# A change to a kernel

A Trainium2 kernel in raw Bass. Each change is traced through the code before it is run; then its result is given, and at the end why.

## The inputs

From the reference program:

~~~python
D_MODEL = 1024
BATCH = 1
SEQ = 512
DEPTH = 2
N_A_LAYERS = DEPTH // 2
N_B_LAYERS = DEPTH - N_A_LAYERS
A_HEADS = 16
A_HEAD_DIM = D_MODEL // A_HEADS
A_QKV_WIDTH = 3 * A_HEADS * A_HEAD_DIM
Q_BLOCK = 128
B_GROUPS = ((128, 1), (512, 4), (2048, 16))
B_N_GROUPS = len(B_GROUPS)
B_HEADS_PER_GROUP = 8
B_HEAD_DIM = 64
B_WINDOW_STEPS = 128
B_Q_WIDTH = B_N_GROUPS * B_HEADS_PER_GROUP * B_HEAD_DIM
B_OUT_WIDTH = B_HEADS_PER_GROUP * B_HEAD_DIM
B_KV_WIDTH = 2 * B_Q_WIDTH
ALIBI_TOTAL_HEADS = B_N_GROUPS * B_HEADS_PER_GROUP
D_FF = 2816
CONV_WIDTH = 3
RMS_EPS = 1e-6
CHUNK = 64
N_EVEN = (DEPTH + 1) // 2
N_ODD = DEPTH // 2
EPS = 1e-6
ROPE_THETA = 10000.0
GM_GROUPS = 4
GM_GROUP_DIM = 128
GM_WIDTH = GM_GROUPS * GM_GROUP_DIM
GM_BLOCK = 128
MLA_HEADS = 8
MLA_Q_RANK = 384
MLA_KV_RANK = 256
MLA_NOPE = 64
MLA_ROPE = 32
MLA_V = 64
MLA_QK = MLA_NOPE + MLA_ROPE
ATTN_BLOCK = 128
EVEN_IN = 2 * GM_WIDTH + MLA_Q_RANK + MLA_KV_RANK + MLA_ROPE
RET_HEADS = 4
def setup_inputs(seed=0):
    out = dict(first_inputs(seed))
    for name, value in second_inputs(seed + 1).items():
        if name != "x":
            out[name + "_2"] = value
    return out
def setup_inputs(seed=0):
    import zlib
    import numpy as np
    out = dict(_drawn_inputs(seed))
    spreads = {}
    factors = {'mla_q_a_norm_2': 4.993,
     'mla_kv_a_norm_2': 3.434,
     'mla_q_norm_2': 4.904,
     'mla_k_norm_2': 5.011,
     'gm_v_norm_2': 3.221,
     'gm_b_s_2': 2.843,
     'ret_out_norm_2': 3.09}
    for name, (base, spread) in spreads.items():
        noise = np.random.default_rng([zlib.crc32(name.encode()), seed]).standard_normal(out[name].shape)
        drawn = base * np.exp(spread * noise) if base else spread * noise
        out[name] = __import__('jax').numpy.asarray(drawn.astype(out[name].dtype))
    for name, factor in factors.items():
        out[name] = (out[name] * factor).astype(out[name].dtype)
    return out
~~~

## The kernel

This version passes the check below. Parts that the changes do not touch are left out, as marked.

~~~python
from contextlib import ExitStack
import numpy as np
import concourse.bass as bass
from concourse import mybir
F32 = mybir.dt.float32
F32R = mybir.dt.float32r
BF16 = mybir.dt.bfloat16
U16 = mybir.dt.uint16
ALU = mybir.AluOpType
ACT = mybir.ActivationFunctionType
AX = mybir.AxisListType.X
S = 512
# ... lines 13 to 18 left out
NSQ = 2
# ... lines 20 to 51 left out
def stages():
    out = []
    def add(*a):
# ... lines 55 to 86 left out
    def __init__(self, sem, step=1):
        self.sem, self.step, self.n, self.value, self.known = sem, step, 0, {}, False
# ... lines 89 to 100 left out
class Queue:
    def __init__(self, e):
        self.e, self.met = e, {}
    def wait_ge(self, sem, value):
        if value > self.met.get(id(sem), 0):
            self.met[id(sem)] = value
            self.e.wait_ge(sem, value)
# ... lines 108 to 112 left out
class Tiles:
    def __init__(self, nc):
        self.nc = nc
    def sb(self, scope, name, shape, dt=F32):
        return scope.enter_context(self.nc.sbuf_tensor("m_" + name, shape, dt))
# ... lines 118 to 121 left out
        self.n, self.par, self.h, self.segs = n, par, h, segs
        self.width = sum(s["n"] for s in segs)
class Unit:
    def __init__(self, n, p, part, parts, jobs, g=0):
        self.n, self.p, self.part, self.jobs, self.g = n, p, part, jobs, g
        self.first, self.final = part == 0, part == parts - 1
def causal_units(pairs):
    units, nj = [], 0
    for p in range(pairs):
        for part, qbs in enumerate([(0, 1), (2,), (3,)]):
            jobs = []
            for par in range(2):
# ... lines 134 to 138 left out
                jobs.append(Job(nj, par, 2 * p + par, segs))
                nj += 1
            units.append(Unit(len(units), p, part, 3, jobs))
    return units
# ... lines 143 to 149 stand in the diff
                for par in range(2):
                    segs, c0 = [], 0
                    for b in blks:
                        lo = max(0, b - 1) if g == 0 else b
# ... lines 154 to 156 left out
                    jobs.append(Job(nj, par, 2 * p + par, segs))
                    nj += 1
                units.append(Unit(len(units), p, part, len(lots), jobs, g))
# ... lines 160 to 171 left out
def build(nc, a):
    ST, NCH = stages()
    ctx = ExitStack()
    with ctx:
        tl = Tiles(nc)
        sb, ring = tl.sb, tl.ring
        def sem(name, step=1):
            s = Signal(ctx.enter_context(nc.semaphore(name)), step)
            signals.append(s)
            return s
        signals = []
        ps = [ctx.enter_context(nc.psum_tensor(f"ps{i}", [128, 512], F32)) for i in range(8)]
# ... lines 184 to 188 left out
        ident = sb(ctx, "ident", [128, 128])
        identb = sb(ctx, "identb", [128, 128], BF16)
# ... lines 191 to 193 left out
        diag = sb(ctx, "diag", [128, S])
        sqs = ring(ctx, "sq", NSQ, [128, S])
# ... lines 196 to 220 left out
        with ExitStack() as c:
            B_q = sb(c, "B_q", [128, 12, S])
# ... lines 223 to 225 left out
            B_top = sb(c, "B_top", [128, 4, 3, 8])
            B_rcr = sb(c, "B_rcr", [128, 16])
            with ExitStack() as c2:
                B_k = sb(c2, "B_k", [128, 12, S])
                B_bias = sb(c2, "B_bias", [128, 2, 512])
                B_P = ring(c2, "B_P", 6, [128, S])
# ... lines 232 to 239 stand in the diff
            E_k = sb(c, "E_k", [128, 8, S])
            E_v = sb(c, "E_v", [128, 4, 512])
            E_r3 = sb(c, "E_r3", [128, S], BF16)
            E_sel = sb(c, "E_sel", [128, 16, 128], BF16)
# ... lines 244 to 276 left out
        A_units, B_units, E_units = causal_units(8), dilated_units(), causal_units(4)
# ... lines 278 to 289 left out
        def bank(*key):
            return ps[bank_of.get(key, 0)]
        d_cf, d_id, d_idb, d_mk = (sem(f"d_{n}", 16) for n in ("cf", "id", "idb", "mk"))
# ... lines 293 to 305 stand in the diff
        s_lo, s_xlo, s_x, s_col, s_diag = (sem(f"s_{n}") for n in ("lo", "xlo", "x", "col", "diag"))
        s_ev, s_step, s_tap, s_gated, s_alo, s_olo, s_ones, s_acc = (
            sem(f"s_{n}") for n in ("ev", "step", "tap", "gated", "alo", "olo", "ones", "acc"))
        s_top, s_inv, s_prob, s_vpt, s_bout = (sem(f"s_{n}") for n in ("top", "inv", "prob", "vpt", "bout"))
        s_psq, s_zero, s_rot, s_hsum, s_kpe = (sem(f"s_{n}") for n in ("psq", "zero", "rot", "hsum", "kpe"))
        def tensor_program(e):
            q = Queue(e)
            free = [(s_ones.sem, 0)] * 8
            taken = {}
            def take(kind, *key):
                ids = dict(main=(0, 1, 2, 3, 4, 5), side=(6, 7), turn=(4, 5), score=(0, 1, 2, 3), out=(6, 7),
                           osc=(0, 1), opv=(2, 3, 4, 5))[kind]
                n = taken[kind] = taken.get(kind, -1) + 1
                bank_of[key] = b = ids[n % len(ids)]
                return b
# ... lines 321 to 327 left out
            def project(s, half, ready, evacuated, hooks={}):
                at = s.first
                for g in s.groups:
                    own = {m: take("main", s.key, m) for m in g}
                    for k in range(s.K):
                        for m in g:
                            w, o = weights(at // CT), at % CT * 128
                            q.wait_ge(*ready(k))
                            if k == 0:
                                q.wait_ge(*free[own[m]])
                            i = mm3(ps[own[m]][:, :], w[:, 0, o:o + 128], w[:, 1, o:o + 128], half(k, 0), half(k, 1),
                                    k == 0, k == s.K - 1)
                            ends = [("chunk", at // CT)] if at % CT == CT - 1 else []
                            if k == s.K - 1:
                                ends.append((s.key, m))
                                free[own[m]] = evacuated(m)
                            if g is s.groups[-1] and m == g[-1]:
                                ends.append((s.key, "k", k))
                            if ends:
                                i.then_inc(*s_mm(*ends))
                            at += 1
                            for hook in hooks.get(at - s.first, ()):
                                hook()
# ... lines 351 to 394 left out
            def xhalf(k, i):
# ... lines 396 to 400 left out
            def attention(pre, units, spec):
# ... lines 402 to 425 left out
                def turn(u):
                    for j in u.jobs:
                        b = take("turn", pre, "turn", j.n)
                        q.wait_ge(*(s_exp if pre == "B" else s_prob)[pre, j.n])
                        q.wait_ge(*free[b])
                        for o in range(0, j.width, 128):
                            i = e.transpose(ps[b][:, o:o + 128], P[j.n % 6][:, o:o + 128], ident[:, :])
                        i.then_inc(*s_turn((pre, j.n)))
                        free[b] = copied(j)[pre, j.n]
                def weighted(u):
# ... lines 436 to 439 left out
                    if u.first:
                        q.wait_ge(*free[b])
                    q.wait_ge(*spec["vready"])
                    lists = [[(j, s["c0"] + 128 * i, kb, s, i == 0, i == len(s["kbs"]) - 1) for s in j.segs
                              for i, kb in enumerate(s["kbs"])] for j in u.jobs]
                    for n in range(max(len(l) for l in lists)):
                        for l in lists:
                            if n < len(l):
                                j, c0, kb, s, first, final = l[n]
                                q.wait_ge(*copied(j)[pre, j.n])
                                i = e.matmul(ps[b][64 * j.par:64 * j.par + 64, spec["to"](u, s)],
                                             spec["v"](u, j, kb), PT[j.n % 4][:, c0:c0 + 128], start=first, stop=final)
                    i.then_inc(*s_pv((pre, u.n)))
                    if u.final:
# ... lines 454 to 466 stand in the diff
            def in_order(u, s):
                return slice(s["oc"], s["oc"] + 128)
            q.wait_ge(*s_ones["ones"])
            project(ST["ain"], xhalf, lambda k: s_xlo["mix0", k],
                    lambda m: s_step["forget", 0] if m == 24 else s_ev["ain", m],
                    {24: [xstat("mix0")], 32: [row("mix0")]})
            project_rows(ST["av"], xhalf, lambda k: s_xlo["mix0", k], lambda ci, tb: s_aev["av", ci, tb])
# ... lines 474 to 496 left out
            q.wait_ge(*free[b])
            q.wait_ge(*s_rowc["mix1"])
            for n in range(4):
                i = e.matmul(ps[b][:, n:n + 1], rb("mix1")[0:1, n:S:4], ones[0:1, 0:1], start=True, stop=True)
            i.then_inc(*s_tok("tok"))
            free[b] = s_aev["tok"]
            project_rows(ST["bv"], xhalf, lambda k: s_xlo["kvn", k], lambda ci, tb: s_aev["bv", ci, tb],
                         lambda ci: ci > 0)
            def B_tile(u):
                return 4 * u.g + u.p
            def B_tokens(u, s):
                return slice(s["oc"], s["oc"] + 128) if u.g == 0 else slice(s["qb"], S, 4)
# ... lines 509 to 515 stand in the diff
                                    ident[:, :])
                i.then_inc(*s_stats(p))
                free[b] = s_soft["rows", p]
            def B_back(p, kind):
                b = take(kind, "back", p)
                q.wait_ge(*free[b])
                q.wait_ge(*s_soft["rows", p])
                for n in range(4):
# ... lines 524 to 558 stand in the diff
                q=lambda u, j, s: B_q[64 * j.par:64 * j.par + 64, B_tile(u), 128 * s["qb"]:128 * s["qb"] + 128],
                k=lambda u, j, s: B_k[64 * j.par:64 * j.par + 64, B_tile(u), 128 * s["kbs"][0]:128 * s["kbs"][-1] + 128],
# ... lines 561 to 570 stand in the diff
            project(ST["ei"], xhalf, lambda k: s_xlo["fm", k], lambda m: s_ev["ei", m], hooks)
            project_rows(ST["eg"], xhalf, lambda k: s_xlo["fm", k], lambda ci, tb: s_aev["eg", ci, tb])
            b = take("side", "sums")
            counted = {"n": 0}
            def sums(tile, h, squared):
                def hook():
                    n = counted["n"]
                    counted["n"] += 1
                    b = bank_of["sums",]
                    if n == 0:
                        q.wait_ge(*free[b])
# ... lines 582 to 584 left out
                    e.matmul(ps[b][0:16, :], E_oneh[0:96, h, :], tile[0:96, :], start=n == 0, stop=n == 15,
                             skip_group_check=True).then_inc(*s_sums(h))
# ... lines 587 to 596 left out
            for g in range(4):
                b = take("main", "gate", g)
                q.wait_ge(*free[b])
                q.wait_ge(*s_zero["wt"])
# ... lines 601 to 604 left out
                i.then_inc(*s_gate(g))
# ... lines 606 to 608 left out
            def E_scale(h):
                for name in ("q", "k"):
                    b = take("turn", "scale", name, h)
                    q.wait_ge(*free[b])
# ... lines 613 to 678 left out
        def vector_program(e):
# ... lines 680 to 743 left out
            def out_projection(s, nm, gain, before):
                half = len(s.chunks) // 2
# ... lines 746 to 761 left out
            def attention(pre, units, spec):
# ... lines 763 to 768 left out
                def tops(u):
                    for j in u.jobs:
# ... lines 771 to 776 left out
                        for si, s in enumerate(j.segs):
                            sc = bank(pre, "score", j.n)[:, s["c0"]:s["c0"] + s["n"]]
                            if pre == "B":
                                q.wait_ge(*spec["biased"](u))
                                i = e.tensor_tensor_reduce(
                                    out=P[j.n % 6][:, s["c0"]:s["c0"] + s["n"]], in0=sc, in1=spec["bias"](u, j, s),
                                    scale=-1.0, scalar=3.0e38, op0=ALU.add, op1=ALU.min, accum_out=mx[:, si:si + 1])
                            else:
                                i = e.reduce_max(mx[:, si:si + 1], sc, AX, negate=True)
                        i.then_inc(*s_top((pre, j.n)))
                def turned(u):
                    j = u.jobs[1]
                    q.wait_ge(*s_turn[pre, j.n])
                    if j.n >= 4:
                        q.wait_ge(*s_pv[pre, (j.n - 4) // 2])
                    e.tensor_copy(spec["PT"][j.n % 4][:, 0:j.width],
                                  bank(pre, "turn", j.n)[:, 0:j.width]).then_inc(*s_vpt((pre, j.n)))
                def normalized(u):
                    for j in u.jobs:
                        ns = len(j.segs)
                        q.wait_ge(*s_exp[pre, j.n])
                        e.reciprocal(stt[j.n % 6][:, 12:12 + ns], columns(j)[0]).then_inc(*s_inv((pre, j.n)))
                    for j in u.jobs:
                        ns, p, st = len(j.segs), P[j.n % 6], stt[j.n % 6]
                        q.wait_ge(*s_inv[pre, j.n])
                        if ns == 4:
                            pv = p[:, :].rearrange("p (s n) -> p s n", s=4)
                            i = e.tensor_tensor(
                                pv, pv, st[:, 12:16].rearrange("p (s o) -> p s o", o=1).broadcast_to([128, 4, 128]), ALU.mult)
                        else:
                            for si, s in enumerate(j.segs):
                                c = slice(s["c0"], s["c0"] + s["n"])
                                i = e.tensor_scalar(p[:, c], p[:, c], st[:, 12 + si:13 + si], None, ALU.mult)
# ... lines 810 to 822 stand in the diff
            def nothing(u):
                pass
            def out_split(pre):
                def out(u):
                    p = u.p if pre == "A" else 4 + u.p
                    q.wait_ge(*s_ohi[pre, u.p])
                    e.tensor_tensor(xs[:, p, 1, :], bank(pre, "out", u.n)[:, :], xs[:, p, 0, :].bitcast(F32),
                                    ALU.subtract).then_inc(*s_olo((pre, u.p)))
# ... lines 831 to 842 left out
            for k in range(1, 8):
# ... lines 844 to 846 left out
                e.tensor_tensor(qsum[:, :], qsum[:, :], first_squares[k - 1][:, :], ALU.add).then_inc(*s_acc(("mix0", k)))
            factors("mix0", rc("mix0"))
            def forget(g):
                z, s1, s2, s3 = A_cw
                q.wait_ge(*s_mm["ain", 24])
                q.wait_ge(*s_rowc["mix0"])
                e.tensor_tensor(z[:, :], bank("ain", 24)[0:16, :], rb("mix0")[0:16, :], ALU.mult).then_inc(*s_step(("forget", 0)))
                q.wait_ge(*s_step["forget", 0])
                e.tensor_scalar(z[:, :], z[:, :], col("bf", 0, 0, 16), None, ALU.add).then_inc(*s_step(("forget", 1)))
            def forget_sum():
# ... lines 857 to 860 left out
                q.wait_ge(*s_soft["forget"])
                done(e.tensor_scalar(z[:, :], z[:, :], 0.0, None, ALU.min), 2)
                done(e.tensor_tensor(z[:, :], s1[:, :], z[:, :], ALU.subtract), 3)
                q.wait_ge(*s_zero["A"])
# ... lines 865 to 963 left out
            def bq(g):
                for m in g:
                    q.wait_ge(*s_mm["bq", m])
# ... lines 967 to 972 left out
            def bk(g):
                for m in g:
                    q.wait_ge(*s_mm["bk", m])
# ... lines 976 to 986 left out
            def chained(p, n, i):
                i.then_inc(*s_step(("lse", p, n)))
                q.wait_ge(*s_step["lse", p, n])
            def B_below(p):
                h = slice(2 * p, 2 * p + 2)
                top = B_top[:, :, 0, h]
                q.wait_ge(*s_soft["nat", p])
                chained(p, "top", e.tensor_reduce(top, B_nat[:, :, :, 1, h].rearrange("p n g h -> p n h g"), AX, ALU.min))
                e.tensor_tensor(B_share[:, :, :, h], B_nat[:, :, :, 1, h],
                                B_top[:, :, 0:1, h].broadcast_to([128, 4, 3, 2]),
                                ALU.subtract).then_inc(*s_step(("lse", p, "below")))
# ... lines 998 to 1026 stand in the diff
                                ALU.subtract).then_inc(*s_xlo(("bmix", p)))
            def B_out(u):
                t = 4 * u.g + u.p
                if u.g:
                    q.wait_ge(*s_pv["B", u.n])
# ... lines 1032 to 1047 stand in the diff
                if u.g == 0:
                    return B_bias[:, j.par, 256 - s["n"]:256]
                return B_bias[:, j.par, 128 + 128 * u.g:256 + 128 * u.g]
# ... lines 1051 to 1060 stand in the diff
            def column(n, i):
                i.then_inc(*s_col(("both", n)))
                q.wait_ge(*s_col["both", n])
            def two_norms():
# ... lines 1065 to 1068 left out
                e.tensor_tensor(r2[:, 4:8], r2[:, 0:4], bank("stat", "m2_0")[:, 0:4], ALU.mult).then_inc(*s_col(("both", 1)))
# ... lines 1070 to 1073 left out
            def x_final(k):
                q.wait_ge(*s_rowc["fm"])
                q.wait_ge(*s_sq["m2_0", k])
                e.scalar_tensor_tensor(out=x[:, k, :], in0=x[:, k, :], scalar=col("fin", k), in1=rb("fm")[:, :],
                                       op0=ALU.mult, op1=ALU.mult).then_inc(*s_x(("fin", k)))
# ... lines 1079 to 1087 left out
            def scaled(m, t):
                q.wait_ge(*s_mm["ei", m])
                q.wait_ge(*s_rowc["m2_0"])
                return e.tensor_tensor(t[:, :], bank("ei", m)[:, :], R[:, :], ALU.mult)
            def ei(g):
                for m in g:
                    if m < 5:
                        t = E_t[m % 2]
                        if m >= 2:
                            q.wait_ge(*s_xlo["cs", m - 2])
# ... lines 1098 to 1100 left out
                        e.scalar_tensor_tensor(out=E_cs[:, m, 1, :], in0=t[:, :],
                                               scalar=col("qa", m) if m < 3 else col("kva", m - 3),
                                               in1=E_cs[:, m, 0, :].bitcast(F32), op0=ALU.mult,
                                               op1=ALU.subtract).then_inc(*s_xlo(("cs", m)))
# ... lines 1105 to 1174 left out
            def piece(i, n):
                i.then_inc(*s_step(("pieces", n)))
                q.wait_ge(*s_step["pieces", n])
# ... lines 1178 to 1213 left out
                    e.scalar_tensor_tensor(out=t[0:96, h, :], in0=bank("scale", name, h)[0:96, :],
                                           scalar=col("gq1" if name == "q" else "gk1", 0, 0, 96), in1=t[0:96, h, :],
                                           op0=ALU.mult, op1=ALU.mult).then_inc(*s_step(("scale", name, h)))
# ... lines 1217 to 1288 left out
        def scalar_program(e):
# ... lines 1290 to 1358 left out
            def out_projection(s, nm):
                half = len(s.chunks) // 2
# ... lines 1361 to 1371 left out
            def attention(pre, units, spec):
                P, PT, stt = spec["P"], spec["PT"], spec["st"]
                def exps(u):
                    for j in u.jobs:
                        ns, p, st = len(j.segs), P[j.n % 6], stt[j.n % 6]
                        total, top = spec["keep"](j) if pre == "B" else (st[:, 8:8 + ns], st[:, 4:4 + ns])
                        q.wait_ge(*s_top[pre, j.n])
# ... lines 1379 to 1381 left out
                        for si, s in enumerate(j.segs):
                            c = slice(s["c0"], s["c0"] + s["n"])
                            i = e.activation(p[:, c], of[:, c], ACT.Exp, bias=top[:, si:si + 1],
                                             scale=-1.0 if pre == "B" else 1.0, accum_out=total[:, si:si + 1])
                        i.then_inc(*s_exp((pre, j.n)))
                def turned(u):
                    for j in u.jobs[:1] if pre == "B" else u.jobs:
                        q.wait_ge(*s_turn[pre, j.n])
                        if j.n >= 4:
                            q.wait_ge(*s_pv[pre, (j.n - 4) // 2])
                        e.activation(PT[j.n % 4][:, 0:j.width], bank(pre, "turn", j.n)[:, 0:j.width],
# ... lines 1393 to 1405 stand in the diff
                    p = u.p if pre == "A" else 4 + u.p
                    e.activation(xs[:, p, 0, :], bank(pre, "out", u.n)[:, :], ACT.Copy).then_inc(*s_ohi((pre, u.p)))
                return out
# ... lines 1409 to 1415 left out
            def ain(g):
                if g[0] == 24:
                    z, s1, s2, s3 = A_cw
                    q.wait_ge(*s_step["forget", 1])
                    e.activation(s1[:, :], z[:, :], ACT.Abs).then_inc(*s_soft(("forget", 0)))
                    q.wait_ge(*s_soft["forget", 0])
                    e.activation(s1[:, :], s1[:, :], ACT.Exp, scale=-1.0).then_inc(*s_soft(("forget", 1)))
                    q.wait_ge(*s_soft["forget", 1])
                    q.wait_ge(*s_ones["ones"])
                    e.activation(s1[:, :], s1[:, :], ACT.Ln, bias=ones[0:16, 0:1]).then_inc(*s_soft("forget"))
            def rows_out(s, dest, scale, ready):
                def evacuate(g):
                    ci = s.groups.index(g)
                    for tb in range(4):
                        q.wait_ge(*s_mm[s.key, ci, tb])
                        q.wait_ge(*ready(ci))
                        e.activation(dest[:, tb, 512 * ci:512 * ci + 512], bank(s.key, ci, tb)[:, :], ACT.Copy,
                                     scale=scale(ci)[:, tb:tb + 1]).then_inc(*s_aev((s.key, ci, tb)))
# ... lines 1434 to 1438 left out
            def ffn_conv(n, key, nxt, gain):
                act, us, ts, vs = F_act[n], F_u[n], F_t[n], F_v[n]
                made = []
                for h in range(2):
                    up, dn = ST[f"{key}.up{h}"], ST[f"{key}.dn{h}"]
                    def high(j, up=up, h=h):
                        q.wait_ge(*s_gated[up.key, j])
                        if h:
                            q.wait_ge(*s_mm[f"{key}.dn0", 7])
                        e.activation(act[:, j, 0, :], vs[j % 2][:, :], ACT.Copy).then_inc(*s_ahi((up.key, j)))
                    def evacuate(g, up=up, high=high):
# ... lines 1450 to 1452 left out
                        for i, m in enumerate(g):
                            q.wait_ge(*s_ev[up.key, m])
                            e.activation(ts[(2 * j + i) % 4][:, :], us[(2 * j + i) % 4][:, 2:S + 2], ACT.Identity,
                                         scale=col(f"cw{n}", 3 * m + 2), bias=col(f"cb{n}", m)).then_inc(*s_conv((up.key, m)))
# ... lines 1457 to 1465 left out
            def ffn_gated(n, key, nxt, gain):
                act, ts, vs = F_act[n], F_t[n], F_v[n]
                for h in range(2):
                    up, dn = ST[f"{key}.up{h}"], ST[f"{key}.dn{h}"]
                    def high(j, up=up, h=h):
                        q.wait_ge(*s_gated[up.key, j])
                        if h:
                            q.wait_ge(*s_mm[f"{key}.dn0", 7])
                        e.activation(act[:, j, 0, :], vs[j % 2][:, :], ACT.Copy).then_inc(*s_ahi((up.key, j)))
# ... lines 1475 to 1495 left out
            def B_rows_out(p):
                q.wait_ge(*s_stats[p])
                if p:
                    q.wait_ge(*s_back[p - 1])
                e.activation(B_rows[0:32, :], bank("stats", p)[0:32, :], ACT.Copy).then_inc(*s_soft(("rows", p)))
# ... lines 1501 to 1507 stand in the diff
            def B_shares(p):
# ... lines 1509 to 1533 stand in the diff
                if u.g == 0:
                    e.activation(B_q[:, u.p, :], bank("B", "out", u.n)[:, :], ACT.Copy).then_inc(*s_ohi(("B", u.p)))
            over(ST["bq"], bq)
            over(ST["bk"], nothing)
            q.wait_ge(*s_tok["tok"])
            e.activation(B_rcr[:, 0:4], bank("tok")[:, 0:4], ACT.Copy).then_inc(*s_aev("tok"))
# ... lines 1540 to 1546 stand in the diff
            hi(ST["ei"].chunks[0] + 3)
            xnorms()
            def ei(g):
                for m in g:
                    if m < 5:
# ... lines 1552 to 1554 left out
                        e.activation(E_cs[:, m, 0, :], t[:, :], ACT.Copy, scale=col(nm, k)).then_inc(*s_xhi(("cs", m)))
# ... lines 1556 to 1567 left out
                    else:
                        q.wait_ge(*s_ev["ei", m])
                        e.activation(E_u[:, m - 6, :], E_t[m % 2][:, :], ACT.Gelu_apprx_tanh).then_inc(*s_soft(("u", m - 6)))
                        if m == 6:
                            row("kva", E_rb[1])
            def eg(g):
                for tb in range(4):
                    q.wait_ge(*s_mm["eg", 0, tb])
                    q.wait_ge(*s_col["both"])
                    e.activation(E_v[:, tb, :], bank("eg", 0, tb)[:, :], ACT.Gelu_apprx_tanh,
                                 scale=rc("m2_0")[:, tb:tb + 1]).then_inc(*s_aev(("eg", 0, tb)))
            def ek(g):
# ... lines 1580 to 1582 left out
                if m >= 2:
                    q.wait_ge(*s_sums[8 + m - 2])
# ... lines 1585 to 1628 left out
            def og(n):
                s = ST[f"og{n}"]
                def evacuate(g):
# ... lines 1632 to 1643 left out
                    if n:
                        q.wait_ge(*s_mm["oo0", 7])
                    e.activation(O_go[:, k, 0, :], t[:, :], ACT.Copy).then_inc(*s_ahi((s.key, k)))
# ... lines 1647 to 1652 left out
        def gpsimd_program(e):
            q = Queue(e)
            def load(out, src, d, event):
                e.dma_start(out, src).then_inc(*d(event))
# ... lines 1657 to 1663 left out
            load(A_sel[:, :, :].bitcast(U16), a["sel"], d_sel, "sel")
            e.memset(A_c3[:, :], 0.0)
            e.memset(A_onr[:, :], 1.0).then_inc(*s_zero("A"))
            def margins(n, after):
                q.wait_ge(*after)
                for u in F_u[n]:
                    i = e.memset(u[:, 0:2], 0.0)
                i.then_inc(*s_zero(("F", n)))
            margins(0, s_mm["aout", 7])
# ... lines 1673 to 1688 stand in the diff
            load(E_sel[:, :, :].bitcast(U16), a["sel"], d_selE, "sel")
            load(E_wt[:, :, :], a["gmw"], d_gmw, "gmw")
            load(E_bB[:, :, :], a["gmb"], d_gmb, "gmb")
            load(E_oneh[:, :, :], a["oneh"], d_oneh, "oneh")
            load(E_rope[:, :], a["ropem"], d_rope, "rope")
            e.memset(E_r3[:, :], 0.0).then_inc(*s_zero("E"))
            q.wait_ge(*s_zero["E"])
            q.wait_ge(*d_gmw["gmw"])
            e.memset(E_wt[64:128, :, 0:64], 0.0).then_inc(*s_zero("wt"))
            q.wait_ge(*s_zero["wt"])
# ... lines 1699 to 1701 left out
            q.wait_ge(*s_mm["f2.dn1", 7])
# ... lines 1703 to 1713 left out
            for h in range(4):
                for n in range(4):
# ... lines 1716 to 1724 left out
                    e.tensor_tensor(sqs[0][:, :], o, o, ALU.mult).then_inc(*s_hsum((h, n, "square")))
                    q.wait_ge(*s_hsum[h, n, "square"])
                    e.tensor_tensor(t[:, :], t[:, :], sqs[0][:, :], ALU.add).then_inc(*s_hsum((h, n)))
        def sync_program(e):
            q = Queue(e)
            e.dma_start(cf[:, :], a["cf"]).then_inc(*d_cf("cf"))
            def load(c):
                if c >= NRAW:
                    q.wait_ge(*s_hi[c - NRAW])
                    q.wait_ge(*s_lo[c - NRAW])
                e.dma_start(raw[c % NRAW][:, :], a["w"][c]).then_inc(*d_w[c % NRAW](("w", c)))
# ... lines 1736 to 1741 left out
            for k in range(8):
                q.wait_ge(*s_x["f3.dn1", k])
# ... lines 1744 to 1756 left out
def host_consts():
    f = np.float32
    o = {}
    def bits(v):
        return (np.ascontiguousarray(v).view(np.uint32) >> 16).astype(np.uint16)
    o["ident"] = np.eye(128, dtype=f)
    o["identb"] = bits(np.eye(128, dtype=f))
    m = np.zeros((128, 2, 128), f)
    i = np.arange(128)
    m[:, 0, :] = np.where(i[:, None] >= i[None, :], 0.0, NEG)
    m[:, 1, :] = np.where(i[:, None] // 64 >= i[None, :] // 64, 0.0, NEG)
    o["maskb"] = bits(m)
    sel = np.zeros((128, 16, 128), f)
    for h in range(16):
# ... lines 1771 to 1783 stand in the diff
    d1 = i[:, None] - i[None, :]
    for h in range(8):
        bias[:, h, 0:256] = np.where((d0 >= 0) & (d0 <= 128), -slopes[0, h] * d0.astype(f), NEG)
# ... lines 1787 to 1789 left out
    oneh = np.zeros((128, 16, 16), f)
# ... lines 1791 to 1795 left out
        return (np.arange(S, dtype=f)[:, None] * inv[None, :]).astype(np.float64).T
# ... lines 1797 to 1897 left out
~~~

## The check

Each version is built for the chip and then run in the instruction-level simulator with its race detector on. The run must end, and the outputs must be finite and agree with the reference within bounds. A version can fail by a data race, a semaphore race, a deadlock, NaN or inf, wrong values, a read of memory that it has not written, or a refusal by the build. The simulator fills memory that was never written with NaN and refuses most reads of bytes that still belong to an earlier tile.

## Change 1, to the kernel above

~~~diff
--- before.py
+++ after.py
@@ -143,7 +143,7 @@
 def dilated_units():
     units, nj = [], 0
     for p in range(4):
-        for g in range(3):
+        for g in (1, 2, 0):
             lots = [[(0, 1), (2, 3)], [(0, 1, 2, 3)], [(0, 1, 2, 3)]][g]
             for part, blks in enumerate(lots):
                 jobs = []
@@ -232,8 +232,6 @@
                 B_PT = ring(c2, "B_PT", 4, [128, S])
                 B_st = ring(c2, "B_st", 6, [128, 16])
         B_rows = qsum
-        B_a3, B_pc = diag[:, :].bitcast(BF16)[:, 0:512], diag[:, :].bitcast(BF16)[:, 512:896].rearrange("p (n c) -> p n c", n=4)
-        B_selp = [sqs[i][:, 0:384].bitcast(BF16).rearrange("p (n s) -> p n s", n=6) for i in range(2)]
         B_share, B_rest = (sqs[i][:, 384:480].rearrange("p (n g h) -> p n g h", n=4, g=3) for i in range(2))
         with ExitStack() as c:
             E_q = sb(c, "E_q", [128, 8, S])
@@ -293,13 +291,12 @@
         d_x = [sem(f"d_x{i}", 16) for i in range(4)]
         d_w = [sem(f"d_w{i}", 16) for i in range(NRAW)]
         d_sel, d_selE = (sem(f"d_{n}", 16) for n in ("sel", "selE"))
-        d_selp = [sem(f"d_selp{i}", 16) for i in range(2)]
         d_bias = [sem(f"d_bias{g}", 16) for g in range(2)]
         d_gmw, d_gmb, d_oneh, d_rope = (sem(f"d_{n}", 16) for n in ("gmw", "gmb", "oneh", "rope"))
         d_ropeo, d_decay, d_out = (sem(f"d_{n}", 16) for n in ("ropeo", "decay", "out"))
         s_mm, s_stat, s_row, s_score, s_turn, s_pv = (sem(f"s_{n}") for n in ("mm", "stat", "row", "score", "turn", "pv"))
-        s_sums, s_gate, s_tok, s_stats, s_back, s_alpha, s_spread, s_scale = (
-            sem(f"s_{n}") for n in ("sums", "gate", "tok", "stats", "back", "alpha", "spread", "scale"))
+        s_sums, s_gate, s_tok, s_stats, s_back, s_spread, s_scale = (
+            sem(f"s_{n}") for n in ("sums", "gate", "tok", "stats", "back", "spread", "scale"))
         s_hi, s_xhi, s_sq, s_root, s_rowc = (sem(f"s_{n}") for n in ("hi", "xhi", "sq", "root", "rowc"))
         s_conv, s_silu, s_ahi, s_aev, s_soft, s_exp, s_pt, s_ohi = (
             sem(f"s_{n}") for n in ("conv", "silu", "ahi", "aev", "soft", "exp", "pt", "ohi"))
@@ -454,13 +451,15 @@
                         free[b] = spec["evacuated"](u)
                 n = len(units)
                 for i in range(n + 3):
+                    if 2 <= i <= n + 1 and pre == "B":
+                        turn(units[i - 2])
                     if i < n:
                         spec["before"](units[i])
                         scores(units[i])
-                    spec["among"](i)
                     if i >= 3:
                         weighted(units[i - 3])
-                    if 2 <= i <= n + 1:
+                    spec["among"](i)
+                    if 2 <= i <= n + 1 and pre != "B":
                         turn(units[i - 2])
             def nothing(u):
                 pass
@@ -509,7 +508,7 @@
             def B_stats(p, kind):
                 b = take(kind, "stats", p)
                 q.wait_ge(*free[b])
-                q.wait_ge(*s_exp["B", B_units[4 * p + 3].jobs[-1].n])
+                q.wait_ge(*s_exp["B", B_units[4 * p + 1].jobs[-1].n])
                 q.wait_ge(*s_zero["B"])
                 for r in range(4):
                     i = e.transpose(ps[b][0:32, r:S:4], B_stat[:, r, :, :, :].rearrange("p g w h -> p (g w h)"),
@@ -524,35 +523,29 @@
                     i = e.transpose(ps[b][:, 32 * n:32 * n + 32], B_rows[0:32, 128 * n:128 * n + 128], ident[0:32, 0:32])
                 i.then_inc(*s_back(p))
                 free[b] = s_soft["nat", p]
-            def B_alpha(p, kind):
-                b = take(kind, "alpha", p)
-                q.wait_ge(*free[b])
-                q.wait_ge(*s_step["pieces", "B", p])
-                for n in range(4):
-                    i = e.transpose(ps[b][:, 0:256].bitcast(BF16)[0:96, 128 * n:128 * n + 128], B_pc[:, n, :], identb[:, :])
-                i.then_inc(*s_alpha(p))
-                free[b] = s_soft["alpha", p]
             def B_spread(p, g, kind):
                 b = take(kind, "spread", p, g)
                 q.wait_ge(*free[b])
-                q.wait_ge(*s_soft["alpha", p])
-                q.wait_ge(*d_selp[p // 2]["selp"])
-                e.matmul(ps[b][:, :], B_selp[p // 2][0:96, 3 * (p % 2) + g, :], B_a3[0:96, :], start=True,
-                         stop=True).then_inc(*s_spread((p, g)))
+                q.wait_ge(*s_step["share", p])
+                for n in range(4):
+                    for par in range(2):
+                        share = B_share[:, n, g, 2 * p + par:2 * p + par + 1].broadcast_to([128, 64])
+                        i = e.matmul(ps[b][64 * par:64 * par + 64, 128 * n:128 * n + 128], share, ident[:, :], start=True,
+                                     stop=True)
+                i.then_inc(*s_spread((p, g)))
                 free[b] = s_step["spread", p, g]
             def B_among(i):
                 for p in range(4):
-                    n = i - 4 * p - 3
+                    n = i - 4 * p
                     if n == 2:
                         B_stats(p, "score")
                     if n == 3:
                         B_back(p, "score")
-                    if n == 5:
-                        B_alpha(p, "score")
-                    if n in (6, 7) and p < 3:
-                        B_spread(p, 0 if n == 6 else 2, "score")
-                        if n == 6:
-                            B_spread(p, 1, "score")
+                    if n == 6:
+                        B_spread(p, 1, "score")
+                        B_spread(p, 2, "score")
+                    if n == (7 if p < 3 else 6):
+                        B_spread(p, 0, "score")
             attention("B", B_units, dict(
                 P=B_P, PT=B_PT, before=nothing, among=B_among, to=B_tokens, vready=s_aev["bv", 2, 3],
                 ready=lambda u, j: [s_ev["bq", B_tile(u)], s_ev["bk", B_tile(u)]],
@@ -561,10 +554,7 @@
                 more=lambda j, s: [],
                 v=lambda u, j, kb: B_v[:, kb, 512 * u.g + 64 * j.h:512 * u.g + 64 * j.h + 64],
                 evacuated=lambda u: (s_bout if u.g else s_ohi)["B", B_tile(u)]))
-            def B_last(g):
-                return lambda: B_spread(3, g, "side")
-            project(ST["bout"], xhalf, lambda k: s_xlo["bmix", k], lambda m: s_x["bout", m],
-                    {4: [lambda: B_alpha(3, "side")], 6: [B_last(0), B_last(1)], 8: [B_last(2)]})
+            project(ST["bout"], xhalf, lambda k: s_xlo["bmix", k], lambda m: s_x["bout", m])
             ffn("f1", "ffn1", after_outproj("ffn1"))
             hooks = {8: [xstat("fm"), xstat("m2_0")], 15: [row("m2_0")], 22: [row("fm")], 31: [xstat("qa", 3)],
                      44: [row("qa")], 46: [xstat("kva", 2)], 62: [row("kva")]}
@@ -810,13 +800,13 @@
                         i.then_inc(*s_prob((pre, j.n)))
                 n = len(units)
                 for i in range(n + 3):
+                    if 2 <= i <= n + 1 and pre == "B":
+                        turned(units[i - 2])
                     if i < n:
                         spec["before"](units[i])
                         tops(units[i])
                     if 1 <= i <= n and pre != "B":
                         normalized(units[i - 1])
-                    if 2 <= i <= n + 1 and pre == "B":
-                        turned(units[i - 2])
                     spec["among"](i)
                     if i >= 3 and units[i - 3].final:
                         spec["out"](units[i - 3])
@@ -998,29 +988,23 @@
             def B_shares(p):
                 h = slice(2 * p, 2 * p + 2)
                 share, rest = B_share[:, :, :, h], B_rest[:, :, :, h]
-                def piece(n):
-                    return B_pc[:, :, 32 * n:32 * n + 24].rearrange("p n (g h) -> p n g h", g=3)[:, :, :, h]
                 q.wait_ge(*s_soft["shares", p])
                 chained(p, 0, e.tensor_tensor(rest, share, B_nat[:, :, :, 0, h], ALU.mult))
                 chained(p, 1, e.reduce_sum(B_top[:, :, 1, h], rest.rearrange("p n g h -> p n h g"), AX))
                 chained(p, 2, e.reciprocal(B_top[:, :, 2, h], B_top[:, :, 1, h]))
-                chained(p, 3, e.tensor_tensor(share, share, B_top[:, :, 2:3, h].broadcast_to([128, 4, 3, 2]), ALU.mult))
-                q.wait_ge(*s_zero["B2"])
-                chained(p, 4, e.tensor_copy(piece(0), share))
-                chained(p, 5, e.tensor_tensor(rest, share, piece(0), ALU.subtract))
-                chained(p, 6, e.tensor_copy(piece(1), rest))
-                chained(p, 7, e.tensor_tensor(rest, rest, piece(1), ALU.subtract))
-                e.tensor_copy(piece(2), rest).then_inc(*s_step(("pieces", "B", p)))
+                e.tensor_tensor(share, share, B_top[:, :, 2:3, h].broadcast_to([128, 4, 3, 2]),
+                                ALU.mult).then_inc(*s_step(("share", p)))
             def B_mix(p, g):
                 o = B_q[:, 4 * g + p, :]
                 q.wait_ge(*s_spread[p, g])
                 q.wait_ge(*(s_bout if g else s_ohi)["B", 4 * g + p])
                 e.tensor_tensor(o, o, bank("spread", p, g)[:, :], ALU.mult).then_inc(*s_step(("spread", p, g)))
-                if g:
+                if g != 1:
                     q.wait_ge(*s_step["spread", p, g])
-                    if g == 2:
-                        q.wait_ge(*s_step["mix", p, 1])
-                    e.tensor_tensor(B_q[:, p, :], B_q[:, p, :], o, ALU.add).then_inc(*s_step(("mix", p, g)))
+                    if g == 0:
+                        q.wait_ge(*s_step["mix", p, 2])
+                    a = B_q[:, 4 + p, :] if g else o
+                    e.tensor_tensor(a, B_q[:, 4 + p, :], B_q[:, 8 + p, :] if g else o, ALU.add).then_inc(*s_step(("mix", p, g)))
             def B_split(p):
                 q.wait_ge(*s_xhi["bmix", p])
                 e.tensor_tensor(xs[:, p, 1, :], B_q[:, p, :], xs[:, p, 0, :].bitcast(F32),
@@ -1032,16 +1016,16 @@
                     e.tensor_copy(B_q[:, t, :], bank("B", "out", u.n)[:, :]).then_inc(*s_bout(("B", t)))
             def B_among(i):
                 for p in range(4):
-                    n = i - 4 * p - 3
-                    if n == 3:
+                    n = i - 4 * p
+                    if n == 4:
                         B_below(p)
-                    if n == 4:
+                    if n == 5:
                         B_shares(p)
                     if n == 6:
+                        B_mix(p, 1)
+                        B_mix(p, 2)
+                    if n == 7:
                         B_mix(p, 0)
-                        B_mix(p, 1)
-                    if n == 7:
-                        B_mix(p, 2)
                     if n == 8:
                         B_split(p)
             def B_bias_of(u, j, s):
@@ -1051,10 +1035,7 @@
             q.wait_ge(*s_zero["B"])
             attention("B", B_units, dict(P=B_P, PT=B_PT, st=B_st, before=nothing, among=B_among, keep=B_keep, bias=B_bias_of,
                                          biased=lambda u: d_bias[min(u.g, 1)]["bias", u.p], out=B_out))
-            B_split(2)
-            B_shares(3)
-            for g in range(3):
-                B_mix(3, g)
+            B_mix(3, 0)
             B_split(3)
             out_projection(ST["bout"], "ffn1", "ffn1", lambda m: s_x["f0.dn1", m])
             ffn_conv(1, "f1", "ffn1", "bout", "fm", "fm")
@@ -1393,13 +1374,15 @@
                                      ACT.Copy).then_inc(*s_pt((pre, j.n)))
                 n = len(units)
                 for i in range(n + 3):
+                    if 2 <= i <= n + 1 and pre == "B":
+                        turned(units[i - 2])
                     if i < n:
                         exps(units[i])
                     spec["among"](i)
                     if i >= 3 and units[i - 3].final:
                         q.wait_ge(*s_pv[pre, units[i - 3].n])
                         spec["out"](units[i - 3])
-                    if 2 <= i <= n + 1:
+                    if 2 <= i <= n + 1 and pre != "B":
                         turned(units[i - 2])
             def out_split(pre):
                 def out(u):
@@ -1501,7 +1484,7 @@
             def B_nat_out(p):
                 q.wait_ge(*s_back[p])
                 if p:
-                    q.wait_ge(*s_step["pieces", "B", p - 1])
+                    q.wait_ge(*s_step["lse", p - 1, 0])
                 e.activation(B_nat[:, :, 1:3, :, :].rearrange("p n g w h -> p n (g w h)"),
                              bank("back", p)[:, 0:128].rearrange("p (n c) -> p n c", n=4),
                              ACT.Copy).then_inc(*s_soft(("nat", p)))
@@ -1509,25 +1492,18 @@
                 share = B_share[:, :, :, 2 * p:2 * p + 2]
                 q.wait_ge(*s_step["lse", p, "below"])
                 e.activation(share, share, ACT.Exp, scale=-1.0).then_inc(*s_soft(("shares", p)))
-            def B_alpha_out(p):
-                q.wait_ge(*s_alpha[p])
-                if p:
-                    q.wait_ge(*s_spread[p - 1, 2])
-                e.activation(B_a3[0:96, :], bank("alpha", p)[:, 0:256].bitcast(BF16)[0:96, :],
-                             ACT.Copy).then_inc(*s_soft(("alpha", p)))
             def B_split(p):
-                q.wait_ge(*s_step["mix", p, 2])
+                q.wait_ge(*s_step["mix", p, 0])
                 e.activation(xs[:, p, 0, :], B_q[:, p, :], ACT.Copy).then_inc(*s_xhi(("bmix", p)))
             def B_among(i):
                 for p in range(4):
-                    n = i - 4 * p - 3
+                    n = i - 4 * p
                     if n == 2:
                         B_rows_out(p)
                     if n == 3:
                         B_nat_out(p)
+                    if n == 4:
                         B_shares(p)
-                    if n == 5:
-                        B_alpha_out(p)
                     if n == 7:
                         B_split(p)
             def B_out(u):
@@ -1540,7 +1516,6 @@
             over(ST["bv"], rows_out(ST["bv"], B_v, lambda ci: rc("mix1") if ci == 0 else B_rcr,
                                     lambda ci: s_aev["tok"] if ci else s_col["mix1"]))
             attention("B", B_units, dict(P=B_P, PT=B_PT, st=B_st, among=B_among, keep=B_keep, out=B_out))
-            B_alpha_out(3)
             B_split(3)
             out_projection(ST["bout"], "ffn1")
             ffn_conv(1, "f1", "fm", "fm")
@@ -1673,16 +1648,10 @@
             q.wait_ge(*s_mm["f0.dn1", 7])
             e.memset(B_stat[:, :, :, :, :], 0.0).then_inc(*s_zero("B"))
             for u in B_units:
-                if u.n == 4:
-                    q.wait_ge(*s_mm["bv", 2, 3])
-                    for half in range(2):
-                        load(B_selp[half][:, :, :].bitcast(U16), a["selp"][:, 6 * half:6 * half + 6, :], d_selp[half], "selp")
-                    e.memset(B_pc[:, :, :], 0.0).then_inc(*s_zero("B2"))
-                    q.wait_ge(*s_zero["B2"])
                 if u.first and u.g < 2:
                     a0, a1 = (0, 256) if u.g == 0 else (256, 512)
                     if u.p:
-                        q.wait_ge(*s_top["B", B_units[u.n - (3 if u.g == 0 else 2)].jobs[-1].n])
+                        q.wait_ge(*s_top["B", B_units[u.n - 3].jobs[-1].n])
                     load(B_bias[:, :, a0:a1], a["biasB"][:, 2 * u.p:2 * u.p + 2, a0:a1], d_bias[u.g], ("bias", u.p))
             margins(1, s_mm["bout", 7])
             q.wait_ge(*s_mm["f1.dn1", 7])
@@ -1771,13 +1740,6 @@
         for b in (0, 32, 64):
             sel[b + h, h, :] = 1.0
     o["sel"] = bits(sel)
-    selp = np.zeros((128, 12, 128), f)
-    for p in range(4):
-        for g in range(3):
-            for b in (0, 32, 64):
-                selp[b + 8 * g + 2 * p, 3 * p + g, :64] = 1.0
-                selp[b + 8 * g + 2 * p + 1, 3 * p + g, 64:] = 1.0
-    o["selp"] = bits(selp)
     slopes = np.exp2(-8.0 * np.arange(1, 25) / 24).astype(f).reshape(3, 8)
     bias = np.full((128, 8, 512), NEG, f)
     d0 = i[:, None] + 128 - np.arange(256)[None, :]
~~~

### Trace

1. Diff in order.
- Unit order per pair becomes g=1, 2, 0.
- The aliases `B_a3`, `B_pc`, `B_selp` go; so do `d_selp` and `s_alpha`.
- Tensor loop: for B, `turn` moves first; `weighted` comes before `among` for all callers.
- `B_stats` waits for unit 4p+1 instead of 4p+3.
- `B_alpha` goes; `B_spread` multiplies a broadcast `B_share` column by `ident` into a score bank.
- The `among` offsets move on three engines, and hooks leave `project(ST["bout"])`.
- Vector and scalar: `turned` first, `B_shares` shorter, `B_mix` accumulates in tile 4+p and then tile p.
- `B_nat_out` waits on `lse, p-1, 0`.
- Gpsimd: the selp load and B2 memset go, and bias waits use u.n-3. The host loses `selp`.

2. Unit numbers: each pair has four units. 4p is g1, 4p+1 is g2, 4p+2 is g0 part 0, 4p+3 is g0 part 1, so there are 16 units and i runs 0..18.

3. Does `B_stats(p)` read rows not yet written, given that g0 follows unit 4p+1? The transposes give 32 rows, "(g w h)" with w=2 and h=8, so B_stat holds two groups. `B_nat_out` fills `B_nat[:, :, 1:3, ...]`, which are groups 1 and 2. Group 0 must therefore reach B_nat without that path (the `B_keep` lines are left out). Groups 1 and 2 are units 4p and 4p+1, and the wait covers both. The next writers of B_stat are tops/exps of unit 4p+4. They follow scores of 4p+4, issued on the tensor queue after the stats of i=4p+2; the Trainium skill's TensorE page says matmuls complete in program order. Closed both ways.

4. Does `B_below(p)` at i=4p+4 see g0's tops of units 4p+2 and 4p+3? It waits `s_soft["nat", p]`. Scalar issues that at i=4p+3 after `exps(4p+3)`, which waited `s_top` of that unit. The g0 tops are therefore done, although a vector result is being reread on Vector. The g0 totals are read by `chained(p, 0, ...)` after `s_soft["shares", p]`, issued on scalar at i=4p+4, behind exps(4p+3) and exps(4p+4). ScalarE is strict FIFO, and the per-job `i.then_inc` on the last of several exps rests on the same order. Closed.

5. Is B_nat overwritten early? `B_nat_out(p)` writes groups 1 and 2 for all h after `lse, p-1, 0`. Reads of these two groups of B_nat for p-1 are the two in `B_below` and the multiply chained as 0; later steps use `rest`, `share` and `B_top`. The multiply is the last reader, so the earlier signal is enough.

6. Dependency walk, iteration 4p+k.
- Tensor stats at 4p+2, scalar rows at 4p+2, tensor back at 4p+3 (waits rows), scalar nat at 4p+3.
- Vector below at 4p+4, scalar shares at 4p+4, vector shares at 4p+5.
- Tensor spreads 1 and 2 at 4p+6, vector mix 1 and 2 at 4p+6.
- Scalar out of g0 at 4p+6, tensor spread 0 at 4p+7, vector mix 0 at 4p+7.
- Scalar split at 4p+7, vector split at 4p+8.

Every item waits on an earlier iteration or on an item of the same iteration whose engine needs nothing later. `turn(i-2)` needs exps of i-2; `turned(i-2)` needs pv of unit i-4, weighted at i-1. No cycle.

7. Last pair. Stats at 14, back at 15, below at 16, shares at 17. At i=18 tensor issues spreads 1, 2, then `n == 6` gives 0. Vector does mix 1 and 2 at 18, then `B_mix(3, 0)` after the loop; scalar out of unit 15 comes at i=18, then `B_split(3)`. Split of pair 2: scalar i=15, vector i=16, both inside the loop, so the deleted `B_split(2)` is not missed.

8. Do score banks 0..3 stall? At i=4p+6: scores on k, k+1, spreads on k+2, k+3, next pair's stats on k. That last waits for the score of job 0 being consumed by vector or scalar at the same i before their `among` (the exact `free` line is left out). At i=4p+7: scores k+1, k+2 (spread 1, freed by mix 1 at 4p+6), spread 0 on k+3 (freed by mix 2), back on k (freed by rows). All are served earlier. At i=18 three spreads take three different banks.

9. New matmul: stationary is a [128,1] slice broadcast to [128,64], fp32; moving is `ident` [128,128], fp32. Output is rows 64par..64par+63, columns 128n..128n+127, each a single start/stop group. out[m, t] = share[t], in natural order since partition t of block n is token 128n+t. The clearing of written-bits by later starts erases no data and nothing accumulates. Eight matmuls fill 128 × 512 before the increment on the last. Both par halves are column tiles with the same row tile, which the PSUM page allows in one bank. The Trainium skill names a step range containing zero for fast weight load, which fp32 does not use. Legal as far as the printed lines show.

10. `B_mix` arithmetic. g=1: tile 4+p is scaled. g=2: tile 8+p is scaled, then 4+p = (4+p)+(8+p); the wait on `spread, p, 2` is a later count of the same Vector semaphore than `spread, p, 1`. g=0: tile p is scaled, then p = (4+p)+p after `mix, p, 2`. `B_split` reads tile p after `mix, p, 0`. The `bout` waits are met: outs of 4p and 4p+1 come at 4p+3 and 4p+4. The local name `a` hides the input dictionary only inside `B_mix`, which does not use it.

11. Were the query tiles still needed? Tile 4g+p is read by its own unit's scores, before its pv; the outs wait for pv. Closed.

12. Bias reload. g1 of pair p waits top of unit 4p-3, which is g2 of p-1, last reader of columns 256:512. g0 (u.n=4p+2) waits top of 4p-1, g0 part 1 of p-1, last reader of 0:256. Each follows from the new order, and neither load waits for a unit needing itself.

13. Removed waits. B2 and `s_mm["bv", 2, 3]` served only selp and B_pc. `B_share` in sqs is first written at i=4, after scores that follow the bv matmuls on the tensor queue. Later sqs writers follow bout matmuls, behind the spreads.

14. For A and E, `weighted` before `among` needs copies made at scalar iteration i-1, which need nothing from tensor `among(i)`. The contents of E's `among` are left out.

15. Weighing: the riskiest new access is the g0 statistics read by `B_below` and `B_shares` without a direct wait; `q.wait_ge(*s_top[pre, j.n])` in `exps`, ahead of the nat signal, and ScalarE FIFO close it. Next is the zero-step stationary operand. No fault found; the forecast is a pass.

Verdict before the run: it passes the check (chance of passing: 82 in 100).

### Result

The version passed the check. It also gave the right result on a Trainium2 chip.

## Why change 1 passed

A near version deadlocked:

~~~text
DeadlockException: Deadlock detected!
simulate(): machine quiescent with 56 timeline(s) still parked — deadlock:
  core 0 I-14783: parked on SemWait { wait: SyncWait { sync_type: semaphore, id: 125, ant_name: Some("s_score"), wait_mode: sem_ge_imm, wait_value: Some(63), wait_reg: None }, receive_overhead_ns: 7 }
  core 0 I-18706: parked on SemWait { wait: SyncWait { sync_type: semaphore, id: 161, ant_name: Some("s_top"), wait_mode: sem_ge_imm, wait_value: Some(63), wait_reg: None }, receive_overhead_ns: 8 }
[cut]
~~~

From that version to this one (the hunks that bear on the fault; 4 others are left out):

~~~diff
--- before.py
+++ after.py
@@ -543,8 +543,8 @@
                         B_back(p, "score")
                     if n == 6:
+                        B_spread(p, 1, "score")
+                        B_spread(p, 2, "score")
+                    if n == (7 if p < 3 else 6):
                         B_spread(p, 0, "score")
-                        B_spread(p, 1, "score")
-                    if n == (7 if p < 3 else 6):
-                        B_spread(p, 2, "score")
             attention("B", B_units, dict(
                 P=B_P, PT=B_PT, before=nothing, among=B_among, to=B_tokens, vready=s_aev["bv", 2, 3],
@@ -1021,10 +1022,10 @@
                     if n == 5:
                         B_shares(p)
+                    if n == 6:
+                        B_mix(p, 1)
+                        B_mix(p, 2)
                     if n == 7:
                         B_mix(p, 0)
-                        B_mix(p, 1)
                     if n == 8:
-                        B_mix(p, 2)
-                    if n == 9:
                         B_split(p)
             def B_bias_of(u, j, s):
~~~

The tight place is the four-bank score ring: `score=(0, 1, 2, 3)`. At i=4p+6, with scores in banks k and k+1 (mod 4), two spreads take k+2 and k+3 and the next pair's stats take k. At i=4p+7 scores need k+1 and k+2, so the first spread must be consumed before Vector reaches `tops` of unit 4p+7. Here `if n == 6:` on Vector runs `B_mix(p, 1)` and `B_mix(p, 2)`, the same two spreads, one iteration earlier. Spread 0 then takes k+3 at 4p+7.

The near version issued spreads 0 and 1 at n=6, but Vector ran both mixes at n=7, after `tops`. Scores of unit 4p+7 then wait for bank k+2, its release waits in `B_mix`, and `B_mix` stands behind `tops` waiting for those scores: a cycle on in-order queues. The numbers fit if each job counts once: `causal_units(8)` gives 48 jobs, so `s_score` 63 is B job 14, the first of unit 7, which is unit 4p+7 for p=0. `s_top` 63 is then the scalar wait for that job. Bank k+2 belongs to the second job, so the two jobs' score matmuls are likely interleaved in left-out lines. The message is cut and does not name the tensor instruction. The rule comes from the code: `free[b] = s_step["spread", p, g]`.

The trace in hindsight. The forecast was right. Step 8 decided it, with "scores k+1, k+2 (spread 1, freed by mix 1 at 4p+6)"; recounted, that is the release the near version lacked. Step 6 places the same mixes correctly. Step 15 ranks the g0 statistics above the ring, though the near version's run points to the ring. Step 3 rested on the left-out `B_keep` lines, step 8 on the left-out `free` lines for scores, step 13 on unprinted uses of the buffers, and step 14 on the left-out `among` of other callers. The pass settles those doubts for the simulator. The correct chip run bears out the result of the broadcast stationary operand of step 9.

To carry over. When extra tiles borrow a ring of PSUM banks inside a software pipeline, count the takes per iteration and check that the engine freeing each borrowed bank does so before it waits for the work that takes that bank next.
